# A change to a kernel

A Trainium2 kernel in raw Bass. Each change is traced through the code before it is run; then its result is given, and at the end why.

## The inputs

From the reference program:

~~~python
D_MODEL = 1024
BATCH = 1
SEQ = 256
DEPTH = 2
N_MIXERS = 2
N_SB_LAYERS = (DEPTH + 1) // 2
N_MLA_LAYERS = DEPTH // 2
Q_BLOCK = 128
EPS = 1e-6
SB_HEADS = 16
SB_HEAD_DIM = D_MODEL // SB_HEADS
MLA_HEADS = 16
MLA_Q_LORA = 256
MLA_KV_LORA = 128
MLA_NOPE_DIM = 64
MLA_ROPE_DIM = 32
MLA_V_DIM = 64
ROPE_THETA = 10000.0
D_FF = 2816
FFN_RESIDUAL_WEIGHT = 0.5
N_NORMS_PER_LAYER = 6
N_A_LAYERS = DEPTH // 2
N_B_LAYERS = DEPTH - N_A_LAYERS
PLE_DIM = 256
NORM_EPS = 1e-6
GATED_NORM_EPS = 1e-5
SSM_EXPAND = 2
D_INNER = SSM_EXPAND * D_MODEL
SSM_HEADDIM = 64
SSM_HEADS = D_INNER // SSM_HEADDIM
SSM_GROUPS = 8
SSM_HPG = SSM_HEADS // SSM_GROUPS
SSM_STATE = 128
CONV_K = 4
CONV_DIM = D_INNER + 2 * SSM_GROUPS * SSM_STATE
D_IN_PROJ = D_INNER + CONV_DIM + SSM_HEADS
SSD_CHUNK = 128
HEAD_DIM = 64
N_Q_HEADS = D_MODEL // HEAD_DIM
N_KV_HEADS = 2
Q_PER_KV = N_Q_HEADS // N_KV_HEADS
WINDOW = 128
ROT_DIM = HEAD_DIM // 4
ROPE_THETA_2 = 500000.0
PEER_HEADS = 8
N_KEYS = 128
def setup_inputs(seed=0):
    out = dict(first_inputs(seed))
    for name, value in second_inputs(seed + 1).items():
        if name != "x":
            out[name + "_2"] = value
    return out
def setup_inputs(seed=0):
    import zlib
    import numpy as np
    out = dict(_drawn_inputs(seed))
    spreads = {}
    factors = {'ssm_conv_b_2': 3.175,
     'ssm_D_2': 2.99,
     'kv_norm_2': 5.363,
     'kv_b_2': 5.688,
     'attn_norm_2': 8.0,
     'q_b_2': 8.0,
     'sinks_2': 8.0,
     'o_b_2': 15.421,
     'ple_norm_2': 6.93}
    for name, (base, spread) in spreads.items():
        noise = np.random.default_rng([zlib.crc32(name.encode()), seed]).standard_normal(out[name].shape)
        drawn = base * np.exp(spread * noise) if base else spread * noise
        out[name] = __import__('jax').numpy.asarray(drawn.astype(out[name].dtype))
    for name, factor in factors.items():
        out[name] = (out[name] * factor).astype(out[name].dtype)
    return out
~~~

## The kernel

This version passes the check below. Parts that the changes do not touch are left out, as marked.

~~~python
import concourse.bass as bass
from concourse import mybir
from contextlib import ExitStack
import numpy as np
F32 = mybir.dt.float32
F32R = mybir.dt.float32r
U32 = mybir.dt.uint32
I32 = mybir.dt.int32
ACT = mybir.ActivationFunctionType
ALU = mybir.AluOpType
AX = mybir.AxisListType
P = 128
D = 1024
T = 256
TB = T // P
KD = D // P
# ... lines 17 to 28 left out
KEYS = 128
TOPK = 16
PH = 8
SUBS = 2 * PH
ROT = 16
NEG = -1.0e30
EPS = 1e-6
BLK = 1024
RING = 4
LAYERS = ["ffn0", "sb", "ffn1", "ffn2", "mla", "ffn3", "ssm", "peer0", "ple0", "swa", "peer1", "ple1"]
# ... lines 39 to 45 left out
    at, n = {}, 0
    for name, count in PARTS:
        at[name] = n
# ... lines 49 to 51 left out
AT = first_blocks()
SLOTS = 4
# ... lines 54 to 65 left out
SECONDS = {AT[part] + 1 for part in FIRST_PART.values()}
TAIL = 4
def split_blocks():
    of_block, made = {}, {"dve": 0, "pool": 0}
    for name, count in PARTS:
        for n in range(count if name in SPLIT_PARTS else 0):
            who = "dve" if (name.startswith("ffn") and AT[name] + n not in SECONDS
# ... lines 73 to 76 left out
SPLIT = split_blocks()
# ... lines 78 to 88 left out
    at, n = {}, 0
    for name, width in COLS:
        at[name] = (n, width)
# ... lines 92 to 94 left out
        at[name] = (n, width)
# ... lines 96 to 100 left out
EXPERT = 2 * D
UNITS = TB * PH
GROUP = 4
EVEN = [(k, k + GROUP) for k in range(0, TOPK, GROUP)]
FINE = [(k, k + 2) for k in range(0, TOPK - 2, 2)] + [(14, 15), (15, 16)]
FRONT = 4
PICKS = UNITS * TOPK
HELD = 11
SPACE = 31808
QUERY = {AT[f"peer{l}_q"] + m: (l, m) for l in range(2) for m in range(SUBS)}
# ... lines 111 to 117 stand in the diff
TURNED_APART = ["ffn1", "ffn2", "ffn3"]
AFTER_NORMED = ["sb", "ffn1", "ffn2", "mla", "ffn3"]
NORM_OF = {"ffn0": 0, "sb": 1, "ffn1": 2, "ffn2": 3, "mla": 4, "ffn3": 5, "ssm": 6, "peer0": 7, "ple0": 8,
           "kv": 9, "swa": 10, "peer1": 11, "ple1": 12}
def build_program(nc, stream, experts, x_in, pos_in, cols_in, rows_in, out):
    n_blocks = AT["end"]
    ctx = ExitStack()
    with ctx:
# ... lines 126 to 139 left out
        ring_hi = sb("ring_hi", [P, SLOTS, BLK], F32R)
        ring_lo_at = placed()
        ring_lo = sb("ring_lo", [P, SLOTS, BLK], F32R)
# ... lines 143 to 148 left out
        arena = sb("arena", [P, SPACE])
# ... lines 150 to 157 left out
        ps = ctx.enter_context(nc.psum_tensor("ps", [P, 8, 512], F32))
# ... lines 159 to 168 left out
        def region(at, *dims):
            n = 1
            for d in dims:
                n *= d
            return split(arena[:, at:at + n], *dims), at + n
        in_arena = {}
        def rounded(name, at, *dims):
            at = -(-at // 8) * 8
            if (name, at) not in in_arena:
                in_arena[name, at] = nc.alloc_sbuf_tensor_at(f"{name}_at{at}", [P, *dims], F32R,
                                                             offset=arena_at + 4 * at)
            n = 1
            for d in dims:
                n *= d
            return in_arena[name, at][(slice(None),) * (1 + len(dims))], at + n
# ... lines 184 to 187 left out
        used = sem("blocks_used")
        hi_ready = sem("block_hi_ready")
        lo_ready = {"dve": sem("block_lo_by_dve"), "pool": sem("block_lo_by_pool")}
# ... lines 191 to 196 left out
        ss_ready, ms_ready, rs_ready = sem("ss_ready"), sem("ms_ready"), sem("rs_ready")
        xn_first, xn_ready = sem("xn_first_tile"), sem("xn_ready")
        xT_ready = sem("xT_ready")
        hT_a, hT_d = sem("hT_by_act"), sem("hT_by_dve")
        silu_ready, hidden_ready = sem("silu_ready"), sem("hidden_ready")
        dve_chain, act_chain = sem("dve_chain"), sem("act_chain")
        out_done = sem("out_done")
        expert_landed = [sem(f"expert_landed{i}") for i in range(HELD)]
        xn, _ = region(0, TB, D)
        ang, _ = region(SPACE - 8 * D, 4, TB, 24)
        ARENA = TB * D
        S = {}
        def of(name):
            if name not in S:
                S[name] = sem(name)
            return S[name]
        n_stats = [0]
        stat_cols = []
        stats_before = {}
        def sb_regions():
            return places(ARENA, ("own", (4, P)), ("oT", (2, KD, T)), ("v", (TB, D)), ("q", (2, T)),
                          ("k", (2, T)), ("az", (2, 384)), ("ez", (2, 384)), ("lz", (2, 384)), ("sp", (2, 384)),
                          ("z", (2, 2, 384)), ("t", (2, 384)), ("a", (2, 384)))
        def places(at, *wanted):
            r = {}
            for name, dims in wanted:
                r[name], at = rounded(name, at, *dims) if name in ROUNDED else region(at, *dims)
            assert at <= SPACE
            return r
        def own_columns(name):
            return arena[:, ARENA:ARENA + OWN_OF[name][1]]
        def ple_regions():
            return rounded("pT", ARENA + 2 * T, 2, 2, T)[0], region(ARENA + 6 * T, TB, D)[0]
        def attention_regions(a):
            own = ([("mp", (TB, MLA_IN)), ("cn", (TB, QL + KVL)), ("cT", (2, 3, T)), ("q", (TB, HEADS * QD)),
                    ("k", (TB, HEADS * QD)), ("v", (TB, HEADS * 64)), ("qkT", (2, 2, 512))] if a == 0 else
                   [("kv_b", (256,)), ("kv", (TB, 256)), ("kd", (TB, 2, P)), ("kT", (2, T)), ("q", (TB, D)), ("qT", (2, T)),
                    ("nsink", (HEADS,)), ("es", (2, 4))])
            return places(ARENA, ("own", (3 * P,)), *own, ("st", (2, 2, 384)), ("p", (2, 2, 384)), ("pT", (2, 384)), ("nm", (2, 4)),
                          ("su", (2, 4)), ("rc", (4,)), ("oT", (2, KD, T)), ("rot", (4, HEADS * 16)))
        def ssm_regions():
# ... lines 238 to 243 left out
            at = ARENA + P + 3 * SH + 6 * P + TB * DI + SG * 2 * T + 4 * T + TB * DI
            r["yT"] = rounded("yT", at, SG, 2, 2, T)[0]
            r["ta2"] = rounded("ta2", at - TB * DI, 2, 2, HPG, P)[0]
            return r
        def peer_regions():
            r = places(ARENA, ("own", (2 * KEYS,)), ("s", (TB, SUBS, KEYS)), ("s2", (2, KEYS)), ("sv", (2, TOPK)),
                       ("si", (2, TOPK)), ("cand", (256,)), ("cand2", (256,)), ("bs", (TOPK,)),
# ... lines 251 to 257 stand in the diff
            return r
        second_projected = row[:, 0, :]
# ... lines 260 to 264 left out
        later_queries = (plain("queries_in_w", w_at, 2, BLK), plain("queries_in_ring_hi", ring_hi_at, SLOTS, BLK),
                         plain("queries_in_ring_lo", ring_lo_at, SLOTS, BLK))
        h_for_queries = plain("h_for_queries", hT_at, KD, T)
        def raw(b):
            l, m = QUERY.get(b, (0, SLOTS))
            if m // SLOTS == 0:
                return region(0, 2, BLK)[0][:, m, :] if m < 2 else later_queries[0][:, m - 2, :]
            if m // SLOTS == 1:
                return ring[:, b % RING, :]
            return later_queries[m // SLOTS - 1][:, b % SLOTS, :]
# ... lines 275 to 278 left out
        def raw_loaded(b):
            return loaded[b % RING] if in_ring(b) else of(f"queries_loaded{QUERY[b][1] // SLOTS}")
        def wait_loaded(e, b, i=None, per_turn=0):
            if not in_ring(b):
                e.wait_ge(raw_loaded(b), 16 * SLOTS * (QUERY[b][0] + 1))
                return
            v = 16 * (turns_before(b) + 1)
            e.wait_ge(loaded[b % RING], v if i is None else i * (16 * per_turn // RING) + v)
        def count(v, i=None, per_turn=0):
# ... lines 288 to 305 stand in the diff
        hT_by = {0: 0}
        for v_, name in enumerate(["ffn0", "sb", "ffn1", "ffn2", "mla", "ffn3", "ssm", "peer0", "ple0", "kv", "swa",
                                   "peer1", "ple1"]):
            hT_by[v_ + 1] = hT_by[v_] + KD
        lows_by = {v: n - KD * sum(v > NORM_OF[f"peer{l}"] for l in range(2)) for v, n in hT_by.items()}
        def bank(k, n=1):
# ... lines 312 to 319 left out
        HALF = D // 2
# ... lines 321 to 323 left out
        LAST_PART = {"sb": "sb_out", "mla": "mla_out", "ssm": "ssm_out", "swa": "swa_out", "ple0": "ple0_gate", "ple1": "ple1_gate"}
        def wait_y(e, n, piece):
            if piece < 2:
                e.wait_ge(y_ready, 2 * n + piece + 1)
            elif LAYERS[n].startswith("peer"):
                e.wait_ge(of("expert_free"), PICKS * (int(LAYERS[n][-1]) + 1))
            else:
                part = LAST_PART.get(LAYERS[n], LAYERS[n])
                e.wait_ge(used, AT[part] + dict(PARTS)[part])
# ... lines 333 to 344 left out
        def wait_x(e, n, piece):
# ... lines 346 to 349 left out
            else:
                e.wait_ge(x_ready, 2 * n + piece)
# ... lines 352 to 369 left out
        def _(sp):
            sp.dma_start(x[:, :, :], x_in.rearrange("(b p) d -> p b d", p=P)).then_inc(x_loaded, 16)
            sp.dma_start(cols[:, :], cols_in[:, 0:NCOLS]).then_inc(cols_loaded, 16)
            sp.dma_start(pos[:, :], pos_in).then_inc(pos_loaded, 16)
            for j in range(RING):
                sp.dma_start(ring[:, j, :], stream[j]).then_inc(loaded[j], 16)
            b = RING
            while b < n_blocks:
                if b in OUTS:
                    first_query = AT[f"peer{OUTS[b]}_q"]
                    if OUTS[b] == 0:
                        sp.wait_ge(used, AT["ssm_z"])
                    else:
                        sp.wait_ge(of("swa_kv"), 1)
                    for m in range(SLOTS):
                        sp.dma_start(raw(first_query + m), stream[first_query + m]).then_inc(raw_loaded(first_query + m), 16)
                if b in QUERY:
# ... lines 387 to 390 left out
                    if m < 2 * SLOTS:
                        who, own = SPLIT[b - 2 * SLOTS][1:]
                        sp.wait_ge(lo_ready[who], own + 1)
                    else:
                        sp.wait_ge(used, AT[f"peer{l}_q"] - SLOTS + m % SLOTS + 1)
                    sp.dma_start(raw(b), stream[b]).then_inc(raw_loaded(b), 16)
                    b += 1
                    continue
                if b in NEXT_IN_RING:
                    sp.wait_ge(used, NEXT_IN_RING[b] + 1)
                    sp.dma_start(raw(b), stream[b]).then_inc(raw_loaded(b), 16)
                    b += 1
                    continue
                way = SPLIT.get(b - RING, (0, "used"))[1]
                end = b
# ... lines 406 to 412 stand in the diff
                if turns < 2:
                    turns = 0
                else:
                    with sp.Fori(0, turns) as i:
                        for j in range(RING):
                            sp.wait_ge(free, i * RING + (first + j))
                            sp.dma_start(ring[:, (b + j) % RING, :], stream[bass.ds(i * RING + (b + j), 1)]
                                         .rearrange("a p n -> (a p) n")).then_inc(loaded[(b + j) % RING], 16)
                for j in range(turns * RING, end - b):
# ... lines 422 to 431 stand in the diff
            pe.wait_ge(cols_loaded, 16)
            def turned(out, b, k):
# ... lines 434 to 443 left out
            def second_transposes_of_x(name):
                if name == "ssm":
                    pe.wait_ge(xn_ready, 1)
                for k in range(KD):
                    if name != "ssm" and k % 4 == 0:
                        if k == 0 and name in AFTER_NORMED:
                            pe.wait_ge(of("x_quarter"), AFTER_NORMED.index(name) + 1)
# ... lines 451 to 455 left out
            def first_transposes_for_peer(l):
                wait_x(pe, BEFORE[f"peer{l}"], 0)
# ... lines 458 to 478 left out
            def first_key_scores(l):
                R = peer_regions()
                subkeys = split(own_columns(f"peer{l}"), 2, KEYS)
                pe.wait_ge(own_loaded, 16 * (own_before(f"peer{l}") + 1))
# ... lines 483 to 505 left out
            def inverse_rows(name, bank_at):
                pe.wait_ge(of("norm_diag"), NORM_ROWS.index(name) + 1)
# ... lines 508 to 527 left out
            def split_column_pair(b, bank_at, i=None, per_turn=0, entering=None):
                wait_split(pe, b, i, per_turn)
                for k in range(KD):
                    if entering is not None:
                        wait_hT(entering, k)
                    hi, lo = ring_parts(b, slice(k * P, (k + 1) * P))
                    pe.matmul(ps[:, bank_at, :], hi, hT[:, :, k, :], start=k == 0, stop=False)
                    last = pe.matmul(ps[:, bank_at, 0:T], lo, hT_hi[:, k, :], start=False, stop=k == KD - 1)
                last.then_inc(used, 1)
            def h_tiles(k, b):
# ... lines 538 to 544 stand in the diff
                for k in range(n):
                    wait_split(pe, first + k)
                    if entering is not None:
# ... lines 548 to 1013 left out
            def peer(l):
# ... lines 1015 to 1049 left out
                def values(n, group):
                    tb = n // PH
                    pe.wait_ge(of("peer_diag"), group_count(l, n, group) + 1)
                    for k in range(*groups_of(n)[group]):
# ... lines 1054 to 1059 left out
                        pe.matmul(ps[:, 2 * tb + 1, :], diag, v[:, HALF:D], start=first, stop=end)\
                          .then_inc(of("expert_free"), 1)
# ... lines 1062 to 1080 left out
            def gate_product(l, k, b, half):
                return by_rows(ps[:, ple_gate_bank(b) + half, :], h_tiles(k, b), AT[f"ple{l}_gate"] + k, half,
                               k == 0, k == KD - 1)
            def ple_beside_values(l, n, group):
                v, pT, first = NORM_OF[f"ple{l}"], ple_regions()[0], AT[f"ple{l}_proj"]
                def project(tb, banks):
                    for k in range(2):
                        wait_split(pe, first + k)
                        for half in range(2):
                            last = by_rows(ps[:, banks + half, :], parts_of(pT)(k, tb), first + k, half, k == 0, k == 1)
# ... lines 1091 to 1102 stand in the diff
                        last = turned(ple_xT(k, 0), 0, k)
                    last.then_inc(of("ple_xT0"), 1)
                if (n, group) in EARLY_GATE:
                    k = EARLY_GATE[n, group]
                    if k == 0:
                        pe.wait_ge(of("ple_hT0_d"), KD * (l + 1))
                    wait_split(pe, AT[f"ple{l}_gate"] + k)
                    for half in range(2):
                        gate_product(l, k, 0, half)
            def ple(l):
                v, first = NORM_OF[f"ple{l}"], AT[f"ple{l}_gate"]
                for k in range(KD):
# ... lines 1115 to 1120 stand in the diff
                        last = gate_product(l, k, 1, half)
# ... lines 1122 to 1128 stand in the diff
                            last = gate_product(l, k, b, half)
                        if halves == (1,):
# ... lines 1131 to 1134 left out
            for name in LAYERS:
# ... lines 1136 to 1147 left out
        def _(act):
# ... lines 1149 to 1154 left out
            def squares(parts, into=arena):
# ... lines 1156 to 1160 left out
                last.then_inc(ss_ready, 1)
# ... lines 1162 to 1167 left out
            def squares_of_x(n, piece):
                b, c = PIECES[piece]
                if n < 0:
                    act.wait_ge(x_loaded, 16)
                elif piece == 0:
                    act.wait_ge(x_first, n + 1)
                else:
                    act.wait_ge(x_ready, 2 * n + piece)
                square(x[:, b, c], xn[:, b, c], piece, None if piece == 1 else ss_ready)
            def squares_of_y(n, piece, weight):
                b, c = PIECES[piece]
                wait_y(act, n, piece)
# ... lines 1180 to 1184 left out
            def squares_of_block(n, b, done=None):
                wait_x(act, n, 2 * b)
                peer_next = n >= 0 and LAYERS[n + 1].startswith("peer")
                square(x[:, b, :], row[:, 1, :] if peer_next else xn[:, b, :], b, done)
            def statistics(n, weight=None):
# ... lines 1190 to 1203 left out
                act.wait_ge(rs_ready, first)
                act.activation(inverse_rms(0), col("ident"), ACT.Copy, scale=rs[:, 0:1]).then_inc(xn_first, 1)
# ... lines 1206 to 1209 left out
            def first_high_parts(n):
# ... lines 1211 to 1223 left out
                act.activation(R["q0"], ps[:, 0, 0:T], ACT.Copy).then_inc(of("peer_q0_kept"), 1)
                act.wait_ge(of("peer_q0T"), l + 1)
                act.activation(R["qT"][:, :, 0:P], split(ps[:, 1, 0:T], 2, P), ACT.Copy).then_inc(of("peer_q0T_kept"), 1)
            def inverse_diagonals():
                act.wait_ge(rs_ready, made[0])
# ... lines 1229 to 1231 left out
            def norm_in(name):
# ... lines 1233 to 1238 left out
                for k in range(KD):
# ... lines 1240 to 1244 left out
                    act.activation(into[:, k, :], in_xT(k, name), ACT.Copy, scale=gain(v, k)).then_inc(hT_a, 1)
# ... lines 1246 to 1278 left out
            def stick_breaking():
# ... lines 1280 to 1297 left out
                act.activation(R["v"][:, 0, :], bank(0, 2), ACT.Copy, scale=rs[:, 0:1]).then_inc(of("sb_v_a"), 1)
# ... lines 1299 to 1321 left out
            def attention(a, R):
                pairs, n0 = HEADS // 2, a * (HEADS // 2)
                def take_q(j):
# ... lines 1325 to 1327 left out
                    if a == 0:
                        act.activation(R["qkT"][0:QD, j % 2], ps[0:QD, 0:2, :], ACT.Copy).then_inc(of("att_qk"), 1)
# ... lines 1330 to 1374 left out
            def mla():
# ... lines 1376 to 1412 left out
                act.activation(R["q"][:, 0, :], bank(0, 3), ACT.Copy).then_inc(of("mla_q_a"), 1)
# ... lines 1414 to 1434 left out
            def ssm():
# ... lines 1436 to 1495 left out
                def b_rows(g):
                    act.wait_ge(of("ssm_Bt"), g + 1)
                    act.activation(R["Bl"][:, g, :], ps[:, 6 + g % 2, 0:P], ACT.Copy).then_inc(of("ssm_Bl"), 1)
                def normed_group(g):
                    act.wait_ge(rs_ready, normed_from + g + 1)
# ... lines 1501 to 1504 left out
                def state(g):
                    act.wait_ge(of("sg_y"), g + 1)
                    act.activation(R["st"][:, g % 2, :], ps[:, 6, 0:T], ACT.Copy).then_inc(of("sg_st"), 1)
                def squares_of_group(g):
# ... lines 1509 to 1512 left out
                    last.then_inc(ss_ready, 1)
# ... lines 1514 to 1547 left out
            def peer(l):
# ... lines 1549 to 1551 left out
                first_stat = made[0]
# ... lines 1553 to 1559 left out
                def query_second(m):
                    act.wait_ge(used, base + m + 1)
                    act.activation(R["qT"][:, m, P:T], query_in(m)[:, P:T], ACT.Copy).then_inc(of("peer_qT"), 1)
                def scores_second(m):
                    act.wait_ge(of("peer_sp"), n0 + m + 1)
                    act.wait_ge(rs_ready, first_stat + 1)
                    act.activation(R["s"][:, 1, m, :], ps[:, 2 + m, P:T], ACT.Copy, scale=rs[:, 1:2]).then_inc(of("peer_s"), 1)
# ... lines 1567 to 1581 left out
                def weights(n, group):
                    first, end = groups_of(n)[group]
                    act.wait_ge(of("peer_a"), group_count(l, n, group) + 1)
# ... lines 1585 to 1591 left out
                    if taken > 0:
                        act.wait_ge(of("expert_free"), taken)
# ... lines 1594 to 1608 left out
                for n in range(UNITS):
                    if n:
                        exponentials(n)
                    for group in range(len(groups_of(n))):
                        m = query_beside(n, group)
                        if m is not None:
                            scores(m - 1)
                        weights(n, group)
                        if m is not None:
                            query(m)
# ... lines 1619 to 1630 stand in the diff
                    if PH + 1 <= n < PH + 1 + SLOTS:
# ... lines 1632 to 1649 stand in the diff
                    act.activation(hT_hi[:, k, P:T], ple_xT(k, 1), ACT.Copy, scale=gain(v, k)).then_inc(hT_a, 1)
# ... lines 1651 to 1660 stand in the diff
                def gate(piece):
                    b, c = PIECES[piece]
                    wait_y(act, layer, piece)
                    act.wait_ge(rs_ready, x_stat)
# ... lines 1665 to 1668 left out
                if entering(layer + 1) is None:
# ... lines 1670 to 1695 left out
        def _(dve):
# ... lines 1697 to 1699 left out
            def row_wait(slot):
                rows[slot] += 16
                dve.wait_ge(row_loaded[slot], rows[slot])
            firsts = [0]
            def rstd(parts):
                dve.wait_ge(rs_ready, means(parts))
            def means(parts):
                stats[0] += 1
                dve.wait_ge(ss_ready, stats[0])
# ... lines 1709 to 1713 left out
            def mean(b, eps):
                stats[0] += 1
                dve.wait_ge(ss_ready, stats[0])
                stat_cols.append((b, b + 1))
                if b == 0:
                    last = dve.tensor_scalar(ms[:, 0:1], ss[:, 0:1], 1.0, eps, ALU.mult, ALU.add)
                else:
                    last = dve.scalar_tensor_tensor(ms[:, 1:2], ss[:, 1:2], eps, ss[:, 2:3], ALU.add, ALU.add)
                last.then_inc(ms_ready, 1)
# ... lines 1723 to 1733 stand in the diff
                    dve.tensor_scalar(inverse_rms(b), col("ident"), rs[:, b:b + 1], None, ALU.mult).then_inc(xn_ready, 1)
            def second_half_scaled(n):
                dve.wait_ge(rs_ready, mean(1, EPS))
                scaled(n, 1)
                scaled(n, 2)
                first_low_part(n)
            def first_low_part(n):
                if entering(n + 1) is not None:
                    make_lo(dve, AT[FIRST_PART[entering(n + 1)]])
# ... lines 1743 to 1746 left out
            def add_normed(n, weight):
# ... lines 1748 to 1756 left out
                row_wait(0)
                y_first = mean(0, EPS / (weight * weight))
                product(0)
                dve.wait_ge(rs_ready, y_first)
                update(0)
                dve.wait_ge(y_squared, sum(m in ("sb", "mla") or m.startswith("ffn") for m in LAYERS[:n + 1]))
# ... lines 1763 to 1769 left out
                dve.wait_ge(rs_ready, y_second)
                if late(n):
                    update_columns(1, slice(0, T)).then_inc(of("x_quarter"), 1)
                    update_columns(1, slice(T, HALF)).then_inc(x_ready, 1)
# ... lines 1774 to 1798 left out
            def first_unit_ended(l, first_stat):
# ... lines 1800 to 1813 left out
                dve.wait_ge(rs_ready, first_stat)
# ... lines 1815 to 1818 left out
            def experts_of_picks(l, n, first, end):
# ... lines 1820 to 1832 left out
                link(dve.scalar_tensor_tensor(R["at"][:, ks], R["pk"][:, 0, ks], float(KEYS), R["pk"][:, 1, ks],
                                              ALU.mult, ALU.add))
                return dve.tensor_scalar(R["idx"].bitcast(U32)[:, n % 2, ks], R["at"][:, ks], float(KEYS * KEYS * l), None,
                                         ALU.add)
            def add(n, y):
                def update(piece):
                    b, c = PIECES[piece]
                    wait_y(dve, n, piece)
                    dve.tensor_tensor(x[:, b, c], x[:, b, c], y(b, c), ALU.add).then_inc((x_first, x_ready)[b], 1)
# ... lines 1842 to 1851 stand in the diff
                    update(1)
                    mean_of_block(0)
# ... lines 1854 to 1859 left out
            def add_piece(n, y, piece):
                b, c = PIECES[piece]
                wait_y(dve, n, piece)
                dve.tensor_tensor(x[:, b, c], x[:, b, c], y(b, c), ALU.add).then_inc((x_first, x_ready)[b], 1)
            def norm_in(name):
# ... lines 1865 to 1867 left out
                hi, lo = (attention_regions(1)["oT"][:, part] for part in range(2)) if name == "swa" else (hT_hi, hT_lo)
                for k in range(KD):
# ... lines 1870 to 1872 left out
                    dve.scalar_tensor_tensor(lo[:, k, :], in_xT(k, name), gain(v, k), hi[:, k, :].bitcast(F32),
                                             ALU.mult, ALU.subtract).then_inc(hT_d, 1)
# ... lines 1875 to 1878 left out
            def kept_row(name, bank_at):
                dve.wait_ge(of("norm_rows"), NORM_ROWS.index(name) + 1)
                dve.tensor_copy(norm_row(), ps[:, bank_at, 0:T]).then_inc(of("norm_row"), 1)
                dve.wait_ge(of("norm_row"), NORM_ROWS.index(name) + 1)
            def split_out(oT, j, y, done):
                link(dve.tensor_copy(oT[:, 0, j, :], y))
                dve.tensor_tensor(oT[:, 1, j, :], y, oT[:, 0, j, :].bitcast(F32), ALU.subtract).then_inc(done, 1)
            def ffn(f, name):
# ... lines 1887 to 1896 left out
                def hidden(c, i=None):
# ... lines 1898 to 1908 left out
                    dve.tensor_tensor(w_lo[:, c % TAIL, :], hid[:, 1, c % 2, :], w_hi[:, c % TAIL, :].bitcast(F32),
                                      ALU.subtract).then_inc(hidden_ready, 1)
# ... lines 1911 to 1925 left out
                for c, early, late in ((18, (54, 55), (56,)), (19, (57, 58), (59,)), (20, (60,), (61,)), (21, (62,), (63, 64))):
# ... lines 1927 to 1931 left out
                    dve.wait_ge(used, base + 3 * (c - TAIL) + 5)
# ... lines 1933 to 1935 left out
            def stick_breaking():
# ... lines 1937 to 1942 left out
                dve.wait_ge(rs_ready, means_of_x())
# ... lines 1944 to 1952 left out
                for j in range(pairs):
# ... lines 1954 to 1963 left out
                    dve.scalar_tensor_tensor(R["sp"], z, 0.0, R["lz"],
                                             ALU.max, ALU.add).then_inc(of("sb_sp"), 1)
# ... lines 1966 to 1972 left out
                    dve.tensor_tensor(R["t"], z, ps[:, 4:6, 0:384], ALU.subtract).then_inc(of("sb_t"), 1)
# ... lines 1974 to 2009 left out
            def attention(a, R):
# ... lines 2011 to 2038 left out
                def taken(j):
# ... lines 2040 to 2042 left out
                    hi, lo = (split(R["oT"][:, part, j, :], TB, P) for part in range(2))
                    link(dve.tensor_copy(hi, y))
                    dve.tensor_tensor(lo, y, hi.bitcast(F32), ALU.subtract).then_inc(of("att_o"), 1)
# ... lines 2046 to 2055 left out
            def mla():
# ... lines 2057 to 2059 left out
                def normed_latents(tb):
                    c = 4 + 2 * tb
                    dve.wait_ge(rs_ready, means([(c, c + 1, 1.0 / QL, EPS), (c + 1, c + 2, 1.0 / KVL, EPS)]))
# ... lines 2063 to 2097 left out
            def swa():
# ... lines 2099 to 2101 left out
                dve.wait_ge(rs_ready, means_of_x())
# ... lines 2103 to 2117 left out
                row_wait(1)
# ... lines 2119 to 2121 left out
                row_wait(0)
# ... lines 2123 to 2132 left out
            def ssm():
# ... lines 2134 to 2170 left out
                dve.tensor_tensor(R["de"], ps[:, 4, 64:128], R["acs"], ALU.subtract).then_inc(of("ssm_de"), 1)
# ... lines 2172 to 2219 left out
                def mean_of(g):
                    stats[0] += 1
                    dve.wait_ge(ss_ready, stats[0])
# ... lines 2223 to 2264 left out
            def peer(l):
                R = peer_regions()
                si, bp = R["si"].bitcast(U32), R["bp"].bitcast(U32)
                layer = LAYERS.index(f"peer{l}")
                in_banks = lambda b, c: bank(2 * b, 2)[:, c]
                def rows_in_psum(tb):
                    if tb == 0:
                        row_wait(0)
# ... lines 2273 to 2275 left out
                def top_keys(n):
                    tb, m = n // PH, n % PH * 2
                    dve.wait_ge(of("peer_s"), SUBS * l + m + 2)
                    link(top16(range(2), lambda c: R["s"][:, tb, m + c, :], lambda c: R["s2"][:, c, :],
                               lambda c, o: R["sv"][:, c, o:o + 8], lambda c, o: si[:, c, o:o + 8]))
                def top_pairs(n):
# ... lines 2282 to 2286 left out
                    dve.tensor_tensor(R["e"][:, n % 2, :], R["bs"], R["bs"][:, 0:1].to_broadcast([P, TOPK]),
                                      ALU.subtract).then_inc(of("peer_e"), 1)
# ... lines 2289 to 2297 left out
                def dots(n, group):
                    h = bank(4 + 2 * (n // PH), 2)
                    for k in range(*groups_of(n)[group]):
                        g = PICKS * l + TOPK * n + k
                        u = R["held"][:, g % HELD, 0:D]
                        dve.wait_ge(expert_landed[g % HELD], 16 * (g // HELD + 1))
                        last = dve.scalar_tensor_tensor(u, u, 1.0, h, ALU.mult, ALU.mult,
                                                        accum_out=R["a"][:, n % 2, k:k + 1])
                    last.then_inc(of("peer_a"), 1)
# ... lines 2307 to 2314 stand in the diff
                mean_of_block(1)
                first_unit_ended(l, first_stat)
                stats_before[f"peer{l}"] = stats[0]
                dve.wait_ge(hT_a, hT_by[NORM_OF[f"peer{l}"]] + KD)
                rows_in_psum(0)
                for n in range(UNITS):
# ... lines 2321 to 2328 left out
                    if n + 1 < UNITS:
                        experts_of(n + 1)
# ... lines 2331 to 2337 stand in the diff
                    if n == PH + 1:
# ... lines 2339 to 2345 stand in the diff
                                          ALU.subtract).then_inc(of("ple_pT"), 1)
                add_piece(layer, in_banks, 1)
                add_piece(layer, in_banks, 2)
                stats_before[f"ple{l}"] = stats[0]
                ple_low_parts(1, hT_a, hT_by[NORM_OF[f"ple{l}"]], hT_d)
                mean_of_block(1)
                make_lo(dve, AT[f"ple{l}_gate"] + 5)
                make_lo(dve, AT[f"ple{l}_gate"] + 7)
            def ple(l):
                sg = ple_regions()[1]
                def gated(b, c):
                    dve.wait_ge(of("ple_gate"), 3 * l + PIECES.index((b, c)) + 1)
# ... lines 2358 to 2381 left out
        def _(pool):
            pool.wait_ge(cols_loaded, 16)
            def powers(first, end):
                for n in range(first, end):
                    a, b = stat_cols[n]
                    pool.wait_ge(ms_ready, n + 1)
                    pool.tensor_tensor(rs[:, a:b], ms[:, a:b], col("nhalf")[:, a:b], ALU.pow).then_inc(rs_ready, 1)
# ... lines 2389 to 2398 left out
            def expert_rows(l, at):
# ... lines 2400 to 2402 left out
                def gather(n, ks):
                    for k in ks:
                        g = PICKS * l + TOPK * n + k
                        if g >= HELD:
                            pool.wait_ge(of("expert_free"), g - HELD + 1)
                        pool.indirect_dma_start(R["held"][:, g % HELD, :], None, experts,
                                                bass.IndirectOffsetOnAxis(ap=idx[:, n % 2, k:k + 1], axis=0))\
                            .then_inc(expert_landed[g % HELD], 16)
# ... lines 2411 to 2416 left out
                for n in range(1, UNITS):
                    pool.wait_ge(of("peer_idx"), UNITS * l + n + 1)
                    if n == PH + 5:
                        powers(at, at + 1)
                    for group, (first, end) in enumerate(EVEN):
# ... lines 2422 to 2429 stand in the diff
                for i in range(DI // P):
                    make_lo(pool, first + i)
                    if i >= 10 and i % 2 == 0:
                        powers(at + (i - 10) // 2, at + (i - 10) // 2 + 1)
                for k in range(DI // P):
                    make_lo(pool, AT["ssm_out"] + k)
# ... lines 2436 to 2489 left out
    both = np.stack([gate[1:early + 1], up[1:early + 1], down[:early]], 1).reshape(-1, P, BLK)
    return [ups(0, 1), both, ups(early + 1, FC), down[early:]]
def weight_stream(a):
# ... lines 2493 to 2499 left out
    def peer(i):
# ... lines 2501 to 2507 left out
def columns(a):
# ... lines 2509 to 2516 left out
    after = np.where(i <= j, f(0), neg)
# ... lines 2518 to 2556 left out
~~~

## The check

Each version is built for the chip and then run in the instruction-level simulator with its race detector on. The run must end, and the outputs must be finite and agree with the reference within bounds. A version can fail by a data race, a semaphore race, a deadlock, NaN or inf, wrong values, a read of memory that it has not written, or a refusal by the build. The simulator fills memory that was never written with NaN and refuses most reads of bytes that still belong to an earlier tile.

## Change 1, to the kernel above

~~~diff
--- before.py
+++ after.py
@@ -111,7 +111,8 @@
 NEXT_IN_RING = {AT[f"peer{l}_q"] + SUBS + i: AT[f"peer{l}_q"] + SLOTS + i for l in range(2) for i in range(RING)}
 OUTS = {AT["ssm_out"]: 0, AT["swa_out"]: 1}
 HELD_BACK = {AT[f"ple{l}_gate"] + 4: PICKS * (l + 1) - 3 for l in range(2)}
-EARLY_GATE = {(PH + 7, 1): 0, (PH + 7, 2): 1, (PH + 7, 4): 2, (PH + 7, 5): 3}
+LAST_GATES = {AT[f"ple{l}_gate"] + 4 + i: PICKS * (l + 1) - HELD + i for l in range(2) for i in range(4)}
+EARLY_GATE = {(PH + 6, 2): 0, (PH + 6, 3): 1, (PH + 7, 0): 2, (PH + 7, 1): 3}
 BEFORE = {"ffn0": -1, "sb": 0, "ffn1": 1, "ffn2": 2, "mla": 3, "ffn3": 4, "ssm": 5, "peer0": 6, "ple0": 7, "kv": 8,
           "peer1": 9, "ple1": 10}
 NORM_ROWS = ["ffn0", "sb", "ffn1", "ffn2", "ffn3"]
@@ -251,7 +252,7 @@
                        ("bp", (TOPK,)), ("pa", (2, TOPK)), ("pf", (2, TOPK)), ("eq", (2, TOPK, TOPK)),
                        ("pk", (2, TOPK)), ("at", (TOPK,)), ("idx", (2, TOPK)), ("e", (2, TOPK)), ("sum", (1,)),
                        ("rc", (1,)), ("gate", (2, TOPK)), ("a", (2, TOPK)), ("g", (2, TOPK)), ("w", (2, TOPK)),
-                       ("held", (HELD, EXPERT)))
+                       ("even", (6,)), ("held", (HELD, EXPERT)))
             r["q0"] = r["cand"]
             r["diag"] = split(row[:, 1, :], 2 * GROUP, P)
             r["qT"] = pick[:, 0:2, :]
@@ -288,18 +289,28 @@
             return v if i is None else i * per_turn + v
         def parts_for_queries(k, t):
             return h_for_queries[:, k, t]
+        held_at = ARENA + 2 * KEYS + TB * SUBS * KEYS + 1784
+        def part(b):
+            if b in LAST_GATES:
+                hi_lo = rounded("gate_parts", held_at + LAST_GATES[b] % HELD * EXPERT, 2, BLK)[0]
+                return hi_lo[:, 0], hi_lo[:, 1]
+            return ring_hi[:, b % SLOTS, :], ring_lo[:, b % SLOTS, :]
         def make_hi(act, b, i=None, per_turn=0):
             wait_loaded(act, b, i, per_turn)
             if b in NEXT_IN_RING:
                 act.wait_ge(used, AT["ple0_proj" if b < AT["peer1_q"] else "ple1_proj"])
+            elif b in LAST_GATES:
+                act.wait_ge(of("expert_free"), LAST_GATES[b] + 1)
+            elif b - SLOTS in LAST_GATES:
+                act.wait_ge(used, b - 2 * SLOTS + 1)
             elif b >= SLOTS:
                 act.wait_ge(used, count(b - SLOTS + 1, i, per_turn))
-            act.activation(ring_hi[:, b % SLOTS, :], raw(b), ACT.Copy).then_inc(hi_ready, 1)
+            act.activation(part(b)[0], raw(b), ACT.Copy).then_inc(hi_ready, 1)
         def make_lo(e, b, i=None, per_turn=0):
             n, who, own = SPLIT[b]
             e.wait_ge(hi_ready, count(n + 1, i, per_turn))
-            e.tensor_tensor(ring_lo[:, b % SLOTS, :], raw(b), ring_hi[:, b % SLOTS, :].bitcast(F32),
-                            ALU.subtract).then_inc(lo_ready[who], 1)
+            hi, lo = part(b)
+            e.tensor_tensor(lo, raw(b), hi.bitcast(F32), ALU.subtract).then_inc(lo_ready[who], 1)
         def wait_split(e, b, i=None, per_turn=0):
             n, who, own = SPLIT[b]
             e.wait_ge(lo_ready[who], count(own + 1, i, per_turn))
@@ -406,7 +417,8 @@
                 while end < n_blocks and end not in QUERY and (end == b or end not in OUTS) and SPLIT.get(end - RING, (0, "used"))[1] == way and (end == b or end not in HELD_BACK):
                     end += 1
                 if b in HELD_BACK:
-                    sp.wait_ge(of("expert_free"), HELD_BACK[b])
+                    pick_of = HELD_BACK[b]
+                    sp.wait_ge(expert_landed[pick_of % HELD], 16 * (pick_of // HELD + 1))
                 first = b - RING + 1 if way == "used" else SPLIT[b - RING][2] + 1
                 free = used if way == "used" else lo_ready[way]
                 turns = (end - b) // RING
@@ -422,10 +434,10 @@
                     sp.wait_ge(free, first + j)
                     sp.dma_start(ring[:, (b + j) % RING, :], stream[b + j]).then_inc(loaded[(b + j) % RING], 16)
                 b = end
-            for b in range(TB):
-                sp.wait_ge(of("result"), 1 + 2 * b)
-                sp.dma_start(out[b * P:(b + 1) * P, :], arena[:, b * D:(b + 1) * D]).then_inc(out_done, 16)
-            sp.wait_ge(out_done, 16 * TB)
+            for n, (b, c) in enumerate((b, slice(h * HALF, (h + 1) * HALF)) for b in range(TB) for h in range(2)):
+                sp.wait_ge(of("result"), n + 1)
+                sp.dma_start(out[b * P:(b + 1) * P, c], xn[:, b, c]).then_inc(out_done, 16)
+            sp.wait_ge(out_done, 16 * 2 * TB)
         @block.tensor
         def _(pe):
             ident = col("ident")
@@ -538,7 +550,8 @@
                 t = slice(b * P, (b + 1) * P)
                 return hT_hi[:, k, t], hT_lo[:, k, t]
             def ring_parts(b, c):
-                return ring_hi[:, b % SLOTS, c], ring_lo[:, b % SLOTS, c]
+                hi, lo = part(b)
+                return hi[:, c], lo[:, c]
             def by_rows(dst, tile, b, half, start, stop):
                 return products(dst, tile, ring_parts(b, slice(half * 512, half * 512 + 512)), start, stop)
             def split_row_blocks(first, n, banks=0, tiles=h_tiles, entering=None):
@@ -1091,12 +1104,12 @@
                         if tb == 0:
                             last.then_inc(used, 1)
                     return last
-                if (n, group) == (PH + 6, 0):
+                if (n, group) == (PH + 5, 0):
                     pe.wait_ge(of("ple_pT"), l + 1)
                     project(1, 4).then_inc(of("ple_second"), 1)
-                if (n, group) == (PH + 6, 1):
+                if (n, group) == (PH + 5, 1):
                     project(0, 0)
-                if (n, group) == (PH + 6, 2):
+                if (n, group) == (PH + 5, 2):
                     pe.wait_ge(of("ple_second_kept"), l + 1)
                     wait_x(pe, BEFORE[f"ple{l}"], 0)
                     for k in range(KD):
@@ -1115,6 +1128,9 @@
                     if k % 4 == 0:
                         wait_x(pe, BEFORE[f"ple{l}"], 1 + k // 4)
                     turned(ple_xT(k, 1), 1, k).then_inc(xT_ready, 1)
+                wait_split(pe, first + TAIL)
+                for half in range(2):
+                    gate_product(l, TAIL, 0, half)
                 for k in range(TAIL):
                     pe.wait_ge(hT_d, lows_by[v] + k + 1)
                     for half in range(2):
@@ -1122,7 +1138,7 @@
                     last.then_inc(used, 1)
                 pe.wait_ge(hT_d, lows_by[v + 1])
                 for b, halves in ((0, (0, 1)), (1, (0,)), (1, (1,))):
-                    for k in range(TAIL, KD):
+                    for k in range(TAIL + (b == 0), KD):
                         if b == 0:
                             wait_split(pe, first + k)
                         for half in halves:
@@ -1619,12 +1635,13 @@
                         if m == SUBS - 1:
                             scores(m)
                         ple_beside_weights(l, n, group)
-                    if n == PH + 2:
-                        squares_of_x(LAYERS.index(f"peer{l}"), 0)
+                    if n == PH + 1:
                         own, w = OWN_OF[f"ple{l}"]
                         act.dma_start(own_columns(f"ple{l}"),
                                       cols_in[:, CAT[own][0]:CAT[own][0] + w]).then_inc(own_loaded, 16)
-                    if n == PH + 4:
+                    if n == PH + 2:
+                        squares_of_x(LAYERS.index(f"peer{l}"), 0)
+                    if n == PH + 3:
                         act.wait_ge(own_loaded, 16 * (own_before(f"ple{l}") + 1))
                         act.activation(ple_regions()[0][:, 0], split(own_columns(f"ple{l}"), 2, T), ACT.Copy)\
                            .then_inc(of("ple_pTh"), 1)
@@ -1632,18 +1649,19 @@
                         make_hi(act, AT[f"ple{l}_proj"] + n - PH - 1)
             def ple_beside_weights(l, n, group):
                 v = NORM_OF[f"ple{l}"]
-                if (n, group) == (PH + 6, 1):
+                if (n, group) == (PH + 5, 1):
                     act.wait_ge(of("ple_second"), l + 1)
                     act.activation(second_projected, bank(4, 2), ACT.Copy).then_inc(of("ple_second_kept"), 1)
-                if (n, group) == (PH + 6, 3):
+                if (n, group) == (PH + 5, 3):
                     act.wait_ge(of("ple_xT0"), l + 1)
                     for k in range(KD):
                         act.activation(hT_hi[:, k, 0:P], ple_xT(k, 0), ACT.Copy, scale=gain(v, k))\
                            .then_inc(of("ple_hT0_a"), 1)
-                if (n, group) in ((PH + 7, 0), (PH + 7, 1)):
+                if (n, group) in ((PH + 6, 0), (PH + 6, 1)):
                     make_hi(act, AT[f"ple{l}_gate"] + 2 + group)
             def ple(l):
                 v = NORM_OF[f"ple{l}"]
+                make_hi(act, AT[f"ple{l}_gate"] + TAIL)
                 for k in range(KD):
                     if k % 4 == 0:
                         act.wait_ge(xT_ready, KD * norms_before(v) + k + 4)
@@ -1651,10 +1669,9 @@
                 if l == 1:
                     load_row(7, 1)
                 layer = LAYERS.index(f"ple{l}")
-                for b in range(TAIL, KD):
+                squares_of_block(layer - 1, 1, ss_ready)
+                for b in range(TAIL + 1, KD):
                     make_hi(act, AT[f"ple{l}_gate"] + b)
-                    if b == TAIL:
-                        squares_of_block(layer - 1, 1, ss_ready)
                 x_stat = made[0]
                 act.preload_act_table(ACT.Sigmoid)
                 sg = ple_regions()[1]
@@ -1723,11 +1740,10 @@
                 return stats[0]
             def own_wait(name):
                 dve.wait_ge(own_loaded, 16 * (own_before(name) + 1))
-            def scaled(n, piece):
+            def scaled(n, piece, columns=None):
                 b, c = PIECES[piece]
+                c = columns or c
                 if n + 1 == len(LAYERS):
-                    if piece == 0:
-                        row_wait(1)
                     dve.scalar_tensor_tensor(xn[:, b, c], x[:, b, c], rs[:, b:b + 1], row[:, 1, c], ALU.mult, ALU.mult)\
                        .then_inc(of("result"), 1)
                 elif piece == 1:
@@ -1842,10 +1858,16 @@
                 update(0)
                 if n + 1 == len(LAYERS):
                     update(1)
-                    dve.wait_ge(rs_ready, mean(0, EPS))
-                    scaled(n, 0)
+                    first_stat = mean(0, EPS)
                     update(2)
-                    second_half_scaled(n)
+                    row_wait(1)
+                    dve.wait_ge(rs_ready, first_stat)
+                    scaled(n, 0, slice(0, HALF))
+                    second_stat = mean(1, EPS)
+                    scaled(n, 0, slice(HALF, D))
+                    dve.wait_ge(rs_ready, second_stat)
+                    scaled(n, 1)
+                    scaled(n, 2)
                     return
                 if LAYERS[n + 1].startswith("peer"):
                     l = int(LAYERS[n + 1][-1])
@@ -2307,8 +2329,8 @@
                 def ple_low_parts(b, high, count_before, done):
                     v, t = NORM_OF[f"ple{l}"], slice(b * P, (b + 1) * P)
                     for k in range(KD):
-                        if k % 4 == 0:
-                            dve.wait_ge(high, count_before + k + 4)
+                        if k % 2 == 0:
+                            dve.wait_ge(high, count_before + k + 2)
                         dve.scalar_tensor_tensor(hT_lo[:, k, t], ple_xT(k, b), gain(v, k),
                                                  hT_hi[:, k, t].bitcast(F32), ALU.mult, ALU.subtract).then_inc(done, 1)
                 first_stat = stats[0]
@@ -2331,7 +2353,7 @@
                     if n == PH - 2:
                         dve.wait_ge(of("peer_qT"), SUBS * (l + 1))
                         rows_in_psum(1)
-                    if n == PH + 7:
+                    if n == PH + 6:
                         ple_low_parts(0, of("ple_hT0_a"), KD * l, of("ple_hT0_d"))
                     for group in range(3, len(groups_of(n))):
                         dots(n, group)
@@ -2339,7 +2361,7 @@
                         add_piece(layer, in_banks, 0)
                     if n == PH + 3:
                         mean_of_block(0)
-                    if n == PH + 5:
+                    if n == PH + 4:
                         dve.wait_ge(of("ple_pTh"), l + 1)
                         pT = ple_regions()[0]
                         dve.tensor_tensor(pT[:, 1], split(own_columns(f"ple{l}"), 2, T), pT[:, 0].bitcast(F32),
@@ -2422,8 +2444,8 @@
                         gather(n, range(first, end))
                         if PH + 3 <= n < PH + 3 + SLOTS and group == 1:
                             make_lo(pool, AT[f"ple{l}_proj"] + n - PH - 3)
-                for k in range(2, TAIL):
-                    make_lo(pool, AT[f"ple{l}_gate"] + k)
+                        if n == PH + 7 and group in (0, 1):
+                            make_lo(pool, AT[f"ple{l}_gate"] + 2 + group)
             def state_space(at):
                 first = AT["ssm_xbc"] + BC_TILES
                 lows(AT["ssm_z"], first)
~~~

### Trace

1. The diff, in order.
- Constants: `LAST_GATES` maps gate blocks 4..7 to picks; `EARLY_GATE` moves to units 14 and 15.
- `peer_regions`: adds `("even", (6,))` before `held`.
- `held_at`, `part`: gate blocks 4..7 get their hi and lo halves inside `held`. `make_hi` and `make_lo` follow, with new waits on `expert_free` and `used`.
- SP: the held-back loads wait on `expert_landed`; the output leaves in four half-tile DMAs on `result`.
- PE: `ring_parts` uses `part`; the ple projection and x transposes move from unit 14 to 13; gate block 4 on tile 0 comes earlier in `ple`.
- ACT: the own-column load, `ple_pTh`, `ple_second_kept`, `ple_hT0_a` and the high parts move one unit earlier; block 1 squares are reordered.
- DVE: `scaled` takes columns; the final norm is reordered; `ple_low_parts` waits every 2 k instead of 4; units move earlier.
- Pool: lows of gates 2 and 3 move into unit 15.

2. `held` placement. After `s` the sizes are 256, 32, 32, 256, 256, 16, 16, 32, 32, 512, 32, 16, 32, 32, 1, 1, 32, 32, 32, 32, 6, which is 1688. So `held` starts at 2048+256+4096+1688 = 8088 and ends at 8088+11*2048 = 30616, below 31808. `held_at` is 8184, which is 96 floats later. Rounding to 8 cannot explain 96, so each gate part covers floats 96..2047 of its slot and 0..95 of the next.

3. Does the spill hit a live row? For l=0 the picks are 245..248, slots 3..6; for l=1 they are 501..504, slots 6..9. The spilled floats are the u half of the next pick, read only by `dots` on DVE. `make_hi(act, AT[f"ple{l}_gate"] + TAIL)` opens ACT's `ple`, after every `weights`, each of which waits `peer_a`. All dots, and the landings DVE waited for, are therefore over. The low part follows through `hi_ready`. The own v half is covered by `expert_free >= LAST_GATES[b] + 1`, for example 246. Consecutive parts are 2048 apart and do not overlap. The odd offset is harmless.

4. Later users of these bytes. For l=0 the parts span 14328..22520. In `attention_regions(1)` `oT` reaches about 14768 and `rot` about 15792. `swa` writes them after the ple0 sum, whose `wait_y` on the last piece needs `used` past the whole gate. `ang` at 23616 lies outside. Closed.

5. Ring slots. Block gate+8+i waits `used >= b - 7`, that is gate+i+1. Gate i increments `used` after its tile-1 product, its last read of the slot. Sound.

6. SP's hold. Pick 253 gives slot 0 and 16*24 = 384; pick 509 gives slot 3 and 16*47 = 752. Each is the exact count after that landing, and an earlier landing on the slot precedes the later gather through `expert_free`. The ring's reuse is still guarded by `lo_ready`.

7. Is there a cycle in the moved work? Own columns load at unit 9, `ple_pTh` at 11, `ple_pT` at 12, PE projects at (13,0) and (13,1), ACT keeps banks 4,5 at (13,1), PE transposes at (13,2), ACT makes high parts at (13,3), DVE low parts at unit 14 ahead of `dots(14, 3)`, and PE uses gate 0 at (14,2). Pool's low of gate 3 follows gathers of picks 244..247, needing `expert_free` 234..237; PE passes 237 at (14,3), before its wait at (15,1). Gate+2's high part at (14,0) needs `used` from (13,1). No cycle appears.

8. PE's added wait on gate+4 in `ple` needs ACT's new first `make_hi`, which needs pick 245's values and SP's load; neither depends on that PE wait. Which line issues Pool's low part is left out. Even if it follows the power of block 1, that needs no PE work behind this wait. Products for b=0 then cover k=4 once and 5..7 in the loop, so no term is lost.

9. Final norm. `result` reaches 1, 2, 3, 4 in the order SP waits: b0 left, b0 right, b1 left, b1 right. A slice object is truthy, so `columns or c` works. `row_wait(1)` still runs once. ACT's scratch squares in `xn` precede the scaled writes through the statistics.

10. `ple_low_parts`: does the shorter wait keep the banks apart? PE waits for `ple_second_kept`, the copy out of `bank(4, 2)`, before the tile-0 transposes, which points to banks 4 and 5. Eight 128-column pieces are 1024 floats, exactly two banks of 512. The exact `ple_xT` line is left out, but with consecutive pieces k=0..3 share a bank.

11. Tile 0 by hand. ACT runs `act.activation(hT_hi[:, k, 0:P], ple_xT(k, 0), ...)` for k=0..7, each incrementing `ple_hT0_a`. Previously DVE waited for 4: ACT had left the first bank before DVE read it. Now `dve.wait_ge(high, count_before + k + 2)` releases DVE at 2, so by this wait alone DVE may read k=0 in bank 4 while ACT reads k=2 or 3 in bank 4. At k=4 the release is at 6, and by this wait alone ACT may still read k=6,7 of bank 5. Nothing else printed orders these reads.

12. Does read against read count? The Trainium skill's page on PSUM says ScalarE reading with VectorE reading one bank and quadrant raises a collision and returns wrong data, at disjoint columns too. All 128 partitions are touched by both engines, so every quadrant is shared. The same pattern occurs for tile 1 with `hT_a`. Bytes are ordered per k; the bank is not.

13. Weighing: the held placement, counts, output order and deadlock questions close. The remaining fault is the ACT and DVE sharing of one PSUM bank after the halved wait, which the old stride of 4 exactly prevented. The forecast is a bank conflict reported as a data race. The doubt is the unprinted `ple_xT` layout and whether the detector counts two reads.

Verdict before the run: it fails with a data race (chance of passing: 45 in 100).

### Result

The version failed with a data race.

~~~text
PsumBankConflict: PSUM bank conflict (core 0): DVE READ(ps) and the earlier Activation READ(ps) both use PSUM bank 6, partitions 0-31, and nothing orders them: the earlier instruction is Activation instruction #1563 and engine DVE is only synchronized with Activation instructions through #1561.
Prior Instruction I-11428 : ACT Activation out=[dt.float32r@hT_set+896:[[4096, 128], [1, 128]]] in=[dt.float32@ps_set+3456:[[4096, 128], [1, 128]], 0, dt.float32@cols_set+619:[[851, 128], [1, 1]], 0] func=ActivationFunctionType.Copy  update:S[hT_by_act]++1
Current Instruction I-16153 : DVE TensorScalarPtr wait:S[hT_by_act]>=66 out=[dt.float32r@hT_set+2176:[[4096, 128], [1, 128]]] in=[dt.float32@ps_set+3072:[[4096, 128], [1, 128]], dt.float32@cols_set+616:[[851, 128], [1, 1]], dt.float32@hT_set+128:[[4096, 128], [1, 128]]] op0=AluOpType.mult reverse0=False op1=AluOpType.subtract reverse1=False apply_transpose=False is_tensor_scalar_addr=False is_scalar_tensor_tensor=True is_tensor_tensor_scan=False negate_second_output=False  update:S[hT_by_dve]++1
~~~

## Trying a fix

Step 11 suspected it for tile 0; the message shows its tile-1 twin. `hT_by_act>=66` is 64+2; DVE reads k=0 at 3072 while Activation #1563 reads k=3 at 3456, both in bank 6. The shared `ple_low_parts` wait must again cover each bank's four pieces.

~~~diff
--- before.py
+++ after.py
@@ -2330,6 +2330,6 @@
                     v, t = NORM_OF[f"ple{l}"], slice(b * P, (b + 1) * P)
                     for k in range(KD):
-                        if k % 2 == 0:
-                            dve.wait_ge(high, count_before + k + 2)
+                        if k % 4 == 0:
+                            dve.wait_ge(high, count_before + k + 4)
                         dve.scalar_tensor_tensor(hT_lo[:, k, t], ple_xT(k, b), gain(v, k),
                                                  hT_hi[:, k, t].bitcast(F32), ALU.mult, ALU.subtract).then_inc(done, 1)
~~~

The wait becomes 68 before the first read of bank 6 and 72 before bank 7, so ACT's four reads of each bank are over; the same lines cover tile 0. ACT makes all eight high parts of a tile without needing a low part of that tile, so no cycle arises. The remaining risk is a second fault hidden in the gate parts inside `held`, the held-back loads or the reordered final norm, whose printed counts and orders close. Chance of passing: 83 in 100.

The patched version passed the check.

The run confirms that the wait for four high parts removes the reported bank conflict and that no second failure lay behind it in the check; the patched version was not run on a chip. The patch cures the fault by real order. It gives up the earlier start of DVE's low parts after two high parts, for tile 1; the rest of the change stays.

## Why change 1 failed

The rule is that ScalarE and VectorE may not access one PSUM bank and quadrant at the same time. It comes from the message and from the Trainium skill's PSUM page: two such reads collide, raise an error and mostly return wrong data, at disjoint columns too. Before the change the wait for four high parts protected these lines. A chip would be harmed if the reads overlap in time (not run).

The trace in hindsight. Steps 11 and 12 decided it: step 11 followed the halved release, and step 12 named tile 1 with `hT_a`, which is the reported pair. Steps 10 and 11 inferred banks 4 and 5 for tile 0, because `ple_xT` is left out; the message shows bank 6 for tile 1. DVE reaches tile 0 of the same layer earlier in its program and the checker did not report it there, so the run does not bear out step 11's tile 0 pair, and nothing printed says why. Step 8 rested on an unprinted Pool line. The failing run settles both doubts of step 13: four pieces share a bank, and the checker counts two reads. The 96-float offset that steps 2 and 3 computed (8184 against 8088) recounts correctly; the patched version kept it and passed.

To carry over. When a wait between two engines that access PSUM is made finer, check that all their accesses to the same bank and quadrant, reads against reads included, are still ordered one way or the other, not only those to the element being read.
